# A change to a kernel

A Trainium2 kernel in raw Bass. Each change is traced through the code before it is run; then its result is given, and at the end why.

## The inputs

From the reference program:

~~~python
D_MODEL = 1024
BATCH = 1
SEQ = 512
DEPTH = 1
DEC_BATCH = 1
DEC_SEQ = 2048
PAST_LEN = 128
N_MEM = 256
BRANCH_W = 512
N_BRANCH = 3
EPS = 1e-6
GLA_HEADS = 4
GLA_DK = 64
GLA_DV = 128
GLA_RANK = 16
GLA_TAU = 16.0
GLA_CHUNK = 64
GLA_Q = GLA_HEADS * GLA_DK
GLA_V = GLA_HEADS * GLA_DV
DIFF_HEADS = 4
DIFF_HD = 64
DIFF_DV = 2 * DIFF_HD
DIFF_QK = DIFF_HEADS * 2 * DIFF_HD
DIFF_V = DIFF_HEADS * DIFF_DV
Q_BLOCK = 128
CROSS_HEADS = 4
CROSS_HD = 128
CROSS_Q = CROSS_HEADS * CROSS_HD
SPLITS = (GLA_Q, GLA_Q, GLA_V, 2 * GLA_RANK, BRANCH_W,
          DIFF_QK, DIFF_QK, DIFF_V, BRANCH_W,
          CROSS_Q, BRANCH_W, N_BRANCH * D_MODEL)
IN_COLS = GLA_Q * 2 + GLA_V + 2 * GLA_RANK + BRANCH_W + DIFF_QK * 2 + DIFF_V + BRANCH_W + CROSS_Q + BRANCH_W + N_BRANCH * D_MODEL
kernel_name = "hybrid_gla_diffattn_memxattn_encoder"
_drawn_inputs = setup_inputs
def setup_inputs(seed: int = 0) -> dict:
    key = jax.random.key(seed)
    ks = jax.random.split(key, 17)
    f32 = jnp.float32
    nrm = lambda k, s: jax.random.normal(k, s, f32)
    return {
        "x_prompt": nrm(ks[0], (BATCH, SEQ, D_MODEL)),
        "x_sample": nrm(ks[1], (DEC_BATCH, DEC_SEQ, D_MODEL)),
        "mem_prompt": nrm(ks[2], (BATCH, N_MEM, D_MODEL)),
        "mem_sample": nrm(ks[3], (DEC_BATCH, N_MEM, D_MODEL)),
        "norm_g": 1.0 + 0.02 * nrm(ks[4], (DEPTH, D_MODEL)),
        "w_in": nrm(ks[5], (DEPTH, D_MODEL, IN_COLS)) * D_MODEL ** -0.5,
        "gla_gate_w2": nrm(ks[6], (DEPTH, 2, GLA_RANK, GLA_Q)) * GLA_RANK ** -0.5,
        "gla_gate_b": 0.1 * nrm(ks[7], (DEPTH, 2, GLA_Q)),
        "gla_norm_g": 1.0 + 0.02 * nrm(ks[8], (DEPTH, GLA_DV)),
        "diff_lambda": 0.1 * nrm(ks[9], (DEPTH, 4, DIFF_HD)),
        "diff_norm_g": 1.0 + 0.02 * nrm(ks[10], (DEPTH, DIFF_DV)),
        "mem_norm_g": 1.0 + 0.02 * nrm(ks[11], (DEPTH, D_MODEL)),
        "w_mem_kv": nrm(ks[12], (DEPTH, D_MODEL, 2 * CROSS_Q)) * D_MODEL ** -0.5,
        "w_branch": nrm(ks[13], (DEPTH, N_BRANCH, BRANCH_W, D_MODEL)) * BRANCH_W ** -0.5,
        "w_out": nrm(ks[14], (DEPTH, D_MODEL, D_MODEL)) * D_MODEL ** -0.5,
        "final_norm_g": 1.0 + 0.02 * nrm(ks[15], (D_MODEL,)),
    }
def setup_inputs(seed=0):
    import zlib
    import numpy as np
    out = dict(_drawn_inputs(seed))
    spreads = {}
    factors = {'norm_g': 3.57,
     'gla_gate_b': 4.502,
     'gla_norm_g': 8.0,
     'diff_lambda': 8.0,
     'diff_norm_g': 8.0,
     'mem_norm_g': 8.0,
     'final_norm_g': 2.859}
    for name, (base, spread) in spreads.items():
        noise = np.random.default_rng([zlib.crc32(name.encode()), seed]).standard_normal(out[name].shape)
        drawn = base * np.exp(spread * noise) if base else spread * noise
        out[name] = __import__('jax').numpy.asarray(drawn.astype(out[name].dtype))
    for name, factor in factors.items():
        out[name] = (out[name] * factor).astype(out[name].dtype)
    return out
~~~

## The kernel

This version passes the check below. Parts that the changes do not touch are left out, as marked.

~~~python
import concourse.bass as bass
from concourse import mybir
from contextlib import ExitStack
import numpy as np
FP32 = mybir.dt.float32
FP32R = mybir.dt.float32r
I32 = mybir.dt.int32
ALU = mybir.AluOpType
ACT = mybir.ActivationFunctionType
AXX = mybir.AxisListType.X
P = 128
D = 1024
KT = D // P
SEQS = (512, 2048)
TOK = sum(SEQS)
# ... lines 16 to 18 left out
CH = 512
EPS = 1e-6
LAMBDA_INIT = 0.2
H = 4
GK = 64
GV = 128
RANK = 16
TAU = 16.0
W = 512
N_FEAT = 16
# ... lines 29 to 32 left out
LEVELS = (64, 32, 16, 8, 4, 2, 1)
class Mem:
    def __init__(self, nc, ctx, phase):
        self.nc, self.ctx, self.phase = nc, ctx, phase
        self.allocated = []
    def sb(self, name, shape, dtype=FP32):
        return self.ctx.enter_context(self.nc.sbuf_tensor(f"{self.phase}_{name}", shape, dtype))
    def ps(self, name, shape):
        return self.ctx.enter_context(self.nc.psum_tensor(f"{self.phase}_{name}", shape, FP32))
    def sem(self, name):
        s = self.nc.alloc_semaphore(f"{self.phase}_{name}")
        self.allocated.append(s)
        return s
# ... lines 46 to 51 left out
    def sems(self, name, n):
        return [self.sem(f"{name}{i}") for i in range(n)]
# ... lines 54 to 57 left out
class Chain:
    def __init__(self, engine, semaphore, base=0):
        self.engine, self.semaphore, self.base, self.n = engine, semaphore, base, 0
# ... lines 61 to 68 left out
    for _ in range(3):
# ... lines 70 to 76 left out
def phase_norm(nc, x_all, gains, ident_dram, hT_hi, hT_lo):
    with ExitStack() as ctx:
        m = Mem(nc, ctx, "norm")
        B = 2
# ... lines 81 to 84 left out
        ident = m.sb("ident", [P, P])
# ... lines 86 to 99 left out
        block = m.block()
# ... lines 101 to 104 left out
        def _(sp):
            sp.dma_start(gain[:, :, :], gains).then_inc(consts_in, 16)
            sp.dma_start(ident[:, :], ident_dram).then_inc(consts_in, 16)
            with sp.Fori(0, n) as i:
                for b in range(B):
                    sp.wait_ge(normed, i * B)
                    sp.dma_start(x[:, b, :], rows(x_all, i * (B * P) + b * P, P)).then_inc(x_in[b], 16)
# ... lines 112 to 131 left out
        def _(dve):
            dve.wait_ge(consts_in, 32)
            for g, (i0, i1) in enumerate(((0, n_x), (n_x, n))):
                with dve.Fori(i0, i1) as i:
                    for b in range(B):
# ... lines 137 to 145 left out
                        for j in range(2):
                            half = slice(4 * j, 4 * j + 4)
# ... lines 148 to 151 left out
        def _(pe):
            pe.wait_ge(consts_in, 32)
            with pe.Fori(0, n) as i:
                for b in range(B):
                    pe.wait_ge(normed, i * B + (b + 1))
                    pe.wait_ge(lo_ready, i * B)
                    for k in range(KT):
                        done = pe.transpose(tp[:, b, k // 4, (k % 4) * P:(k % 4 + 1) * P], xn[:, b, k * P:(k + 1) * P], ident[:, :])
                    done.then_inc(transposed, 1)
def phase_project(nc, name, hT_hi, hT_lo, first_token, n_chunks, w_stream, n_stream, w_narrow, w_values, featT, narrowT, values):
    with ExitStack() as ctx:
        m = Mem(nc, ctx, name)
        NV, NN = len(w_values), len(w_narrow)
        SLOTS, BANKS, TT, COLS = 2, 4, CH // P, W // P
# ... lines 166 to 181 left out
        stored = m.sems("stored", SLOTS)
        block = m.block()
        def resident_piece(u):
# ... lines 185 to 187 left out
            cols = slice(c * P, (c + 1) * P)
# ... lines 189 to 195 left out
        def _(sp):
# ... lines 197 to 200 left out
            with sp.Fori(0, n_chunks) as c:
                sp.wait_ge(unit_done, c * per)
                for k in range(KT):
                    cols = bass.ds(c * CH + first_token, CH)
# ... lines 205 to 223 left out
        def _(pool):
            for u in range(n_split):
                _, hi, lo = resident_piece(u)
                pool.wait_ge(hi_split, u + 1)
                pool.tensor_tensor(lo, raw[:, u % SLOTS], hi, ALU.subtract).then_inc(lo_split, 1)
            with pool.Fori(0, n_chunks) as c:
                with pool.Fori(0, n_stream // SLOTS) as i:
                    for s in range(SLOTS):
                        pool.wait_ge(hi_split, c * n_stream + i * SLOTS + (n_split + s + 1))
                        pool.tensor_tensor(w_lo[:, s], raw[:, raw_slot[s]], w_hi[:, s], ALU.subtract).then_inc(lo_split, 1)
        @block.tensor
        def _(pe):
            with pe.Fori(0, n_chunks) as c:
                for u in range(n_resident):
# ... lines 238 to 242 left out
                    for k in range(KT):
# ... lines 244 to 247 left out
                        else:
                            v, t = divmod(u - NN, TT)
                            tok = slice(t * P, (t + 1) * P)
# ... lines 251 to 263 left out
        def _(act):
            act.preload_act_table(ACT.Exp)
            with act.Fori(0, n_chunks) as c:
                for u in range(n_resident):
# ... lines 268 to 277 left out
                    act.dma_start(dst, out[:, s]).then_inc(stored[s], 16)
                with act.Fori(0, n_stream // BANKS) as i:
                    for b in range(BANKS):
# ... lines 281 to 283 left out
                        act.wait_ge(stored[s], c * (16 * out_per[s]) + i * (16 * BANKS // SLOTS) + 16 * (out_before[s] + b // SLOTS))
                        act.activation(out[:, s], acc[:, (n_resident + b) % BANKS], ACT.Copy).then_inc(evacuated, 1)
                        act.wait_ge(evacuated, unit)
                        dst = featT[bass.ds(i * BANKS + b, 1), :, bass.ds(c * CH, CH)].rearrange("o p t -> p (o t)")
                        act.dma_start(dst, out[:, s]).then_inc(stored[s], 16)
            for s in range(SLOTS):
                act.wait_ge(stored[s], n_chunks * 16 * out_per[s])
def phase_decay(nc, narrowT, w2, L_hi, L_lo):
    with ExitStack() as ctx:
        m = Mem(nc, ctx, "decay")
        B, N2 = 4, 2 * H * GK
        K = 2 * RANK + 1
# ... lines 296 to 302 left out
        glr_in = m.sems("glr_in", B)
# ... lines 304 to 308 left out
        stored = m.sems("stored", B)
        block = m.block()
        n = TOK // P // B
        @block.sync
        def _(sp):
            sp.dma_start(weights[:, :], w2).then_inc(weights_in, 16)
            with sp.Fori(0, n) as i:
                for b in range(B):
                    sp.wait_ge(logits_ready, i * B)
                    sp.dma_start(glr[0:K - 1, b], narrowT[0:K - 1, bass.ds(i * (B * P) + b * P, P)]).then_inc(glr_in[b], 16)
                for b in range(B):
                    dst = bass.ds(i * (B * P) + b * P, P)
                    sp.wait_ge(lo_ready, i * B + (b + 1))
                    sp.dma_start(L_hi[dst, :], hi[:, b].bitcast(FP32)).then_inc(stored[b], 16)
                    sp.dma_start(L_lo[dst, :], lo[:, b].bitcast(FP32)).then_inc(stored[b], 16)
            for b in range(B):
                sp.wait_ge(stored[b], n * 32)
        @block.tensor
        def _(pe):
            pe.wait_ge(weights_in, 16)
            pe.wait_ge(ones_ready, 1)
            with pe.Fori(0, n) as i:
                for b in range(B):
                    pe.wait_ge(glr_in[b], i * 16 + 16)
                    pe.wait_ge(L_ready, i * B)
                    pe.matmul(logits[:, b], glr[:, b], weights[:, :], start=True, stop=True).then_inc(logits_ready, 1)
        @block.scalar
        def _(act):
            act.preload_act_table_set("natural_log_exp_and_others")
            with act.Fori(0, n) as i:
                for b in range(B):
                    step = Chain(act, act_steps, i * (3 * B) + 3 * b)
                    act.wait_ge(logits_ready, i * B + (b + 1))
                    step(act.activation(mag[:, b], logits[:, b], ACT.Abs))
                    step(act.activation(expo[:, b], mag[:, b], ACT.Exp, scale=-1.0))
                    act.wait_ge(L_ready, i * B)
                    step(act.activation(log[:, b], expo[:, b], ACT.Ln, bias=1.0))
        @block.vector
        def _(dve):
            dve.memset(glr[K - 1:K, :, :], 1.0).then_inc(ones_ready, 1)
            with dve.Fori(0, n) as i:
                for b in range(B):
                    dve.wait_ge(act_steps, i * (3 * B) + (3 * b + 3))
                    dve.wait_ge(stored[b], i * 32)
                    dve.scalar_tensor_tensor(L[:, b], logits[:, b], 0.0, log[:, b], ALU.min, ALU.subtract).then_inc(L_ready, 1)
                    dve.wait_ge(L_ready, i * B + (b + 1))
                    dve.tensor_copy(hi[:, b], L[:, b]).then_inc(hi_ready, 1)
                    dve.wait_ge(hi_ready, i * B + (b + 1))
                    dve.tensor_tensor(lo[:, b], L[:, b], hi[:, b], ALU.subtract).then_inc(lo_ready, 1)
N_TYPES = len(LEVELS) + 2
LAST, INTER = 0, N_TYPES - 1
def gla_matrices():
    sums = np.zeros((2, P, N_TYPES, P), np.float32)
    pairs = np.zeros((2, len(LEVELS), P, P), np.int32)
    s, x = np.meshgrid(np.arange(P), np.arange(P), indexing="ij")
    sums[0, :, LAST], sums[0, :, INTER] = s > x, s <= x
    for n, half in enumerate(LEVELS):
        block, odd = x // half, (x // half) % 2 == 1
        sums[0, :, 1 + n] = np.where(odd, (block * half <= s) & (s <= x), (x < s) & (s < (block + 1) * half))
        pairs[0, n] = odd & (s // half == block - 1)
    sums[1] = sums[0, ::-1, :, ::-1]
    pairs[1] = pairs[0, :, ::-1, ::-1]
    picked = np.zeros((P, 2, len(LEVELS), P // 2), np.int32)
    for d in range(2):
        for n, half in enumerate(LEVELS):
            picked[:, d, n] = pairs[d, n].reshape(P, P // (2 * half), 2, half)[:, :, 1 - d].reshape(P, P // 2)
    return np.ascontiguousarray(sums.transpose(1, 0, 2, 3)), picked
def queries(ap, n, d):
    half = LEVELS[n]
    if len(ap.shape) == 2:
        return ap.rearrange("p (n two m) -> p n two m", two=2, m=half)[:, :, 1 - d, :]
    return ap.rearrange("p h (n two m) -> p h n two m", two=2, m=half)[:, :, :, 1 - d, :]
def phase_gla_forward(nc, featT, L_hi_dram, L_lo_dram, v_dram, sums_dram, picked_dram, diag_dram, ident_dram,
                      o_dram, qb_dram, kb_dram, decb_dram):
    with ExitStack() as ctx:
        m = Mem(nc, ctx, "glaf")
        S, PAIRS, NL = 2, H // 2, len(LEVELS)
        GROUP = 3
        LG = 4
        qk = m.sb("qk", [P, S, 4, P])
        L_hi, L_lo = (m.sb(f"L_{s}", [P, S, 2, PAIRS, P], FP32R) for s in ("hi", "lo"))
        v = m.sb("v", [P, S, H, GV])
        sums_raw = m.sb("sums_raw", [P, 2, N_TYPES * P])
        sums = m.sb("sums", [P, 2, N_TYPES * P], FP32R)
        picked = m.sb("picked", [P, 2, NL, P // 2], I32)
# ... lines 394 to 420 stand in the diff
        o_ready = m.sem("o_ready")
# ... lines 422 to 588 stand in the diff
        S, PAIRS = 2, H // 2
        qb = m.sb("qb", [P, S, PAIRS, P])
        kb = m.sb("kb", [P, S, PAIRS, P])
        dec = m.sb("dec", [P, S, PAIRS])
        v = m.sb("v", [P, S, H, GV])
        o = m.sb("o", [P, S, H * GV])
        total = m.sb("total", [P, H, GV])
        sq = m.sb("sq", [P, H, GV])
        normed_o = m.sb("normed_o", [P, S, H, GV])
        gain = m.sb("gain", [P, GV])
        ident = m.sb("ident", [P, P])
        stat = m.sb("stat", [P, 4, H])
        state = m.sb("state", [P, PAIRS, GV])
        out = m.sb("out", [P, S, H, P])
        o_ps = m.ps("o_ps", [P, S, 2, 512])
        d_ps = m.ps("d_ps", [P, S, 512])
        t_ps = m.ps("t_ps", [P, S, H, P])
        consts_in = m.sem("consts_in")
        tile_in = m.sems("tile_in", S)
        loads_started = m.sem("loads_started")
        o_done = m.sem("o_done")
        delta_done = m.sem("delta_done")
        cleared = m.sem("cleared")
        state_ready = m.sem("state_ready")
        steps = m.sem("steps")
        normed = m.sem("normed")
        turned = m.sem("turned")
        copied = m.sem("copied")
        stored = m.sems("stored", S)
        block = m.block()
        STEPS = 4 + RSQRT_STEPS
        GROUPS = [(0, SEQS[0] // P, 0), (SEQS[0] // P, TOK // P, SEQS[0])]
        def groups(engine, body):
            for group, (j0, j1, first) in enumerate(GROUPS):
                with engine.Fori(0, (j1 - j0) // S) as i:
                    for b in range(S):
                        t0 = engine.snap((first + (j1 - j0 - 1 - b) * P) - i * (S * P))
                        body(i * S + (j0 + b), i + j0 // S, b, group, t0)
        @block.sync
        def _(sp):
            sp.dma_start(gain[:, :], gain_dram).then_inc(consts_in, 16)
            sp.dma_start(ident[:, :], ident_dram).then_inc(consts_in, 16)
            def load(n, i, b, group, t0):
                sp.wait_ge(normed, i * S)
                sp.wait_ge(state_ready, i * S)
                sp.sem_inc(loads_started, 1)
                tok = bass.ds(t0, P)
                sp.dma_start(qb[:, b].rearrange("p a t -> p (a t)"), qb_dram[tok, :]).then_inc(tile_in[b], 16)
                sp.dma_start(kb[:, b].rearrange("p a t -> p (a t)"), kb_dram[tok, :]).then_inc(tile_in[b], 16)
                sp.dma_start(dec[:, b], decb_dram[tok, :]).then_inc(tile_in[b], 16)
                sp.dma_start(v[:, b].rearrange("p h v -> p (h v)"), v_dram[tok, :]).then_inc(tile_in[b], 16)
                sp.dma_start(o[:, b], o_dram[tok, :]).then_inc(tile_in[b], 16)
            groups(sp, load)
        @block.tensor
        def _(pe):
            pe.wait_ge(consts_in, 32)
            def tile(n, i, b, group, t0):
                pe.wait_ge(tile_in[b], i * 80 + 80)
                pe.wait_ge(cleared, group + 1)
                pe.wait_ge(state_ready, n)
                pe.wait_ge(normed, i * S)
                for h in range(H):
                    r = slice(GK * (h % 2), GK * (h % 2 + 1))
                    done = pe.matmul(o_ps[:, b, h % 2, h // 2 * GV:(h // 2 + 1) * GV], qb[r, b, h // 2], state[r, h // 2], start=True, stop=True)
                done.then_inc(o_done, 1)
# ... lines 654 to 656 left out
                done.then_inc(delta_done, 1)
# ... lines 658 to 661 left out
                done.then_inc(turned, 1)
            groups(pe, tile)
        @block.vector
        def _(dve):
            dve.wait_ge(consts_in, 32)
            dve.tensor_scalar(gain[:, :], gain[:, :], GK ** -0.5, None, ALU.mult).then_inc(steps, 1)
            def tile(n, i, b, group, t0):
                dve.wait_ge(o_done, n + 1)
                dve.wait_ge(delta_done, n + 1)
                for a in range(PAIRS):
                    done = dve.scalar_tensor_tensor(state[:, a], state[:, a], dec[:, b, a:a + 1], d_ps[:, b, a * GV:(a + 1) * GV], ALU.mult, ALU.add)
                done.then_inc(state_ready, 1)
# ... lines 674 to 682 left out
                dve.wait_ge(turned, i * S)
# ... lines 684 to 686 left out
            for group, (j0, j1, first) in enumerate(GROUPS):
                if group:
                    dve.wait_ge(o_done, j0)
                    dve.wait_ge(state_ready, j0)
                dve.memset(state[:, :, :], 0.0).then_inc(cleared, 1)
                dve.wait_ge(cleared, group + 1)
# ... lines 693 to 696 left out
        def _(act):
            act.preload_act_table(ACT.Exp)
            def tile(n, i, b, group, t0):
                act.wait_ge(turned, n + 1)
                act.wait_ge(stored[b], i * 16)
                act.activation(out[:, b].rearrange("p h t -> p (h t)"), t_ps[:, b].rearrange("p h t -> p (h t)"), ACT.Copy).then_inc(copied, 1)
                act.wait_ge(copied, n + 1)
                act.dma_start(oT[0:H, :, bass.ds(t0, P)].rearrange("h p t -> p h t"), out[:, b]).then_inc(stored[b], 16)
            groups(act, tile)
            for b in range(S):
                act.wait_ge(stored[b], TOK // P // S * 16)
def phase_diff(nc, name, featT, v_dram, first, T, alibi_dram, slopes_dram, lambda_dram, ident_dram, o_dram):
    with ExitStack() as ctx:
        m = Mem(nc, ctx, name)
        S, HD, G, LAG = 2, 64, 4, 5
        nq, half = T // P, min(T, 1024)
# ... lines 713 to 732 left out
        ident = m.sb("ident", [P, P])
        stat = m.sb("stat", [P, S, 10])
        MAX, NEG_MAX, SUM, RATIO = 0, 4, 6, 8
# ... lines 736 to 739 left out
        t_ps = m.ps("t_ps", [P, 2, G * P])
        oT_ps = m.ps("oT_ps", [P, G * P])
        o_ps = m.ps("o_ps", [P, G, P])
        consts_in = m.sem("consts_in")
        cleared = m.sem("cleared")
        k_in, k_hi_ready, k_ready = (m.sem(f"k_{s}") for s in ("in", "hi_ready", "ready"))
        v_in, v_hi_ready, v_ready = (m.sem(f"v_{s}") for s in ("in", "hi_ready", "ready"))
# ... lines 747 to 759 left out
        turned = m.sem("turned")
# ... lines 761 to 767 left out
        stored = m.sems("stored", 2)
        sp_passed, act_passed, dve_passed, pool_passed = (m.sem(f"{e}_passed") for e in ("sp", "act", "dve", "pool"))
# ... lines 770 to 772 left out
        block = m.block()
        class Unit:
            def __init__(self, c, u):
# ... lines 776 to 790 left out
        def turns(engine, body):
            with engine.Fori(0, BODIES) as c:
                for u in range(U):
                    body(Unit(c, u), True)
            for u in range(LAG):
                body(Unit(BODIES, u), False)
        def slot(u, c):
# ... lines 798 to 832 left out
        def _(pool):
# ... lines 834 to 844 left out
            def turn(u, has_scores):
# ... lines 846 to 857 left out
        def _(pe):
# ... lines 859 to 864 left out
            def scores(u, b):
                i, cols = keys(b)
# ... lines 867 to 899 left out
            def turn(u, has_scores):
# ... lines 901 to 918 left out
        def _(act):
# ... lines 920 to 930 left out
            def exponentials(u, b):
                i, cols = keys(b)
                s, h = (u.old_slot, u.old_h) if i else (u.slot, u.h)
                act.wait_ge(max_ready, u.n * 2 + (1 - i))
                act.sem_inc(act_passed, 1)
                act.activation(p[:, s, i, cols], p[:, s, i, cols], ACT.Exp, bias=stat[:, s, NEG_MAX + i:NEG_MAX + i + 1],
                               scale=one(slopes, h + 1)[:, 1:2], accum_out=parts[:, s, i, b % halves:b % halves + 1]).then_inc(p_ready, 1)
# ... lines 938 to 1081 left out
def phase_cross(nc, featT, kT_dram, v_dram, ident_dram, o_dram):
    with ExitStack() as ctx:
        m = Mem(nc, ctx, "cross")
        S, HD = 2, P
# ... lines 1086 to 1093 left out
        ident = m.sb("ident", [P, P])
# ... lines 1095 to 1097 left out
        t_ps = m.ps("t_ps", [P, 2, 2, 512])
        o_ps = m.ps("o_ps", [P, S, H, HD])
# ... lines 1100 to 1106 left out
        turned = m.sem("turned")
# ... lines 1108 to 1110 left out
        stored = m.sems("stored", S)
        block = m.block()
        GROUPS = [(g, j0 // S, j1 // S) for g, (j0, j1) in enumerate([(0, SEQS[0] // P), (SEQS[0] // P, TOK // P)])]
# ... lines 1114 to 1119 left out
        def _(sp):
            sp.dma_start(ident[:, :], ident_dram).then_inc(consts_in, 16)
            for g in range(2):
                rows_of = slice(g * N_MEM, (g + 1) * N_MEM)
                sp.dma_start(kT[:, g], kT_dram[:, :, rows_of].rearrange("h p s -> p h s")).then_inc(consts_in, 16)
                sp.dma_start(v[:, g], v_dram[rows_of, :].rearrange("(n p) v -> p n v", p=P)).then_inc(consts_in, 16)
            def load(n, i, b, g):
                sp.wait_ge(scores_done, i * S)
                sp.dma_start(q[:, b], featT[CQ_BLOCK:CQ_BLOCK + H, :, bass.ds(n * P, P)].rearrange("h p t -> p h t")).then_inc(q_in[b], 16)
            tiles(sp, load)
# ... lines 1130 to 1187 left out
def phase_heads(nc, diff_o, cross_o, gains_dram, ident_dram, oT):
    with ExitStack() as ctx:
        m = Mem(nc, ctx, "heads")
        S, NO = 2, 2
# ... lines 1192 to 1194 left out
        ident = m.sb("ident", [P, P])
        stat = m.sb("stat", [P, 4, H])
        out = m.sb("out", [P, S, NO, H * P])
        t_ps = m.ps("t_ps", [P, S, NO, H * P])
# ... lines 1199 to 1202 left out
        turned = m.sem("turned")
        copied = m.sem("copied")
        stored = m.sems("stored", S)
        block = m.block()
# ... lines 1207 to 1209 left out
        def _(sp):
            sp.dma_start(gain[:, :], gains_dram).then_inc(consts_in, 16)
            sp.dma_start(ident[:, :], ident_dram).then_inc(consts_in, 16)
            for g, (t0, t1) in enumerate(((0, SEQS[0]), (SEQS[0], TOK))):
                heads = diff_o[g][2 * CH:, :].rearrange("(h t) v -> t h v", h=H)
                with sp.Fori(0, (t1 - t0) // P // S) as i:
                    for b in range(S):
                        sp.wait_ge(turned, i * S + t0 // P)
                        sp.dma_start(o[:, b, 0], heads[bass.ds(i * (S * P) + b * P, P)]).then_inc(o_in[b], 16)
                        sp.dma_start(o[:, b, 1].rearrange("p h v -> p (h v)"), cross_o[bass.ds(i * (S * P) + (b * P + t0), P), :]).then_inc(o_in[b], 16)
# ... lines 1220 to 1262 left out
def phase_merge(nc, x_all, hT_hi, hT_lo, oT, w_z, w_gb, w_o, final_gain, ident_dram, y):
    with ExitStack() as ctx:
        m = Mem(nc, ctx, "merge")
        S, NZ, NG, NO, NB, WT = 2, 12, 24, KT, 3, W // P
# ... lines 1267 to 1281 left out
        ident = m.sb("ident", [P, P])
# ... lines 1283 to 1299 left out
        turned = m.sem("turned")
# ... lines 1301 to 1303 left out
        block = m.block()
# ... lines 1305 to 1356 left out
        def split_hi(act, c, n, s, kt, free=True):
# ... lines 1358 to 1407 left out
        def _(pool):
            def low(c, n, s, kt):
                pool.wait_ge(hi_split, c * UNITS + n + 1)
                pool.tensor_tensor(w_lo[:, s, 0:kt], raw[:, s, 0:kt], w_hi[:, s, 0:kt], ALU.subtract).then_inc(lo_split, 1)
            with pool.Fori(0, NC) as c:
                for first, count, kt in ((0, NZ, KT), (NZ, NG, RAW), (COMB, NO, KT)):
                    with pool.Fori(0, count // S) as i:
                        for s in range(S):
                            low(c, i * S + (first + s), s, kt)
# ... lines 1417 to 1516 left out
    featT, glrT = scratch("featT", N_FEAT, P, TOK), scratch("glrT", P, TOK)
    memkT, mem_v = scratch("memkT", H, P, MEM), scratch("mem_v", MEM, W)
    gla_v, diff_v = scratch("gla_v", TOK, W), scratch("diff_v", TOK, W)
    L_hi, L_lo = scratch("L_hi", TOK, W), scratch("L_lo", TOK, W)
# ... lines 1521 to 1552 left out
    sums, picked = gla_matrices()
# ... lines 1554 to 1591 left out
~~~

## The check

Each version is built for the chip and then run in the instruction-level simulator with its race detector on. The run must end, and the outputs must be finite and agree with the reference within bounds. A version can fail by a data race, a semaphore race, a deadlock, NaN or inf, wrong values, a read of memory that it has not written, or a refusal by the build. The simulator fills memory that was never written with NaN and refuses most reads of bytes that still belong to an earlier tile.

## Change 1, to the kernel above

~~~diff
--- before.py
+++ after.py
@@ -394,27 +394,27 @@
         diag = m.sb("diag", [P, P])
         ident = m.sb("ident", [P, P])
         X = m.sb("X", [P, 2, PAIRS, N_TYPES, P])
-        Q = m.sb("Q", [P, 2, PAIRS, N_TYPES - 1, P])
-        K = m.sb("K", [P, 2, PAIRS, N_TYPES - 1, P])
+        Q = m.sb("Q", [P, S, 2, PAIRS, N_TYPES - 1, P])
+        K = m.sb("K", [P, S, 2, PAIRS, N_TYPES - 1, P])
         k_tok = m.sb("k_tok", [P, 2, PAIRS, P])
-        att = m.sb("att", [P, 2, PAIRS, P])
+        att = m.sb("att", [P, S, 2, PAIRS, P])
         o = m.sb("o", [P, S, H * GV])
         state = m.sb("state", [P, PAIRS, GV])
-        z_ps = m.ps("z_ps", [P, 3, 512])
-        att_ps = m.ps("att_ps", [P, 2, LG, PAIRS, P // 2])
-        o_ps = m.ps("o_ps", [P, 2, 512])
-        td_ps = m.ps("td_ps", [P, 2, PAIRS, P])
-        t_ps, d_ps = td_ps[:, 0], td_ps[:, 1]
+        dec = m.sb("dec", [P, S, 2, PAIRS])
+        z_ps = m.ps("z_ps", [P, 2, 512])
+        att_ps = m.ps("att_ps", [P, 2, 2, LG, PAIRS, P // 2])
+        otd_ps = m.ps("otd_ps", [P, 2, 2, PAIRS, P])
+        o_ps, d_ps, t_ps = otd_ps[:, :, 0], otd_ps[:, 0, 1], otd_ps[:, 1, 1]
         consts_in = m.sem("consts_in")
-        loads_started = m.sem("loads_started")
         sums_ready = m.sem("sums_ready")
         qk_in, L_in, v_in = (m.sems(n, S) for n in ("qk_in", "L_in", "v_in"))
         z_done = m.sem("z_done")
         x_ready = m.sem("x_ready")
-        mixed = m.sem("mixed")
+        dec_ready = m.sem("dec_ready")
+        q_mixed = m.sem("q_mixed")
+        k_mixed = m.sem("k_mixed")
         pairs_done = m.sem("pairs_done")
         picked_done = m.sem("picked_done")
-        picks_started = m.sem("picks_started")
         turned = m.sem("turned")
         k_ready = m.sem("k_ready")
         o_done = m.sem("o_done")
@@ -422,167 +422,272 @@
         delta_done = m.sem("delta_done")
         state_ready = m.sem("state_ready")
         cleared = m.sem("cleared")
-        stored = m.sems("stored", S)
-        back_stored = m.sem("back_stored")
-        dec = m.sb("dec", [P, PAIRS])
-        dec_ready = m.sem("dec_ready")
+        stored, qb_stored, dec_stored = (m.sems(n, S) for n in ("stored", "qb_stored", "dec_stored"))
+        kb_stored = m.sem("kb_stored")
+        sp_passed, dve_passed, pool_passed = (m.sem(f"{e}_passed") for e in ("sp", "dve", "pool"))
         block = m.block()
-        Z, NGR = 2 * PAIRS, -(-NL // LG)
-        PG, PK = 1 + 2 * NGR, 1 + 2 * NL
-        TILES = [(0, SEQS[0] // P), (SEQS[0] // P, TOK // P)]
+        N, Z, ZU = TOK // P, 2 * PAIRS, 2 * PAIRS * (N_TYPES // GROUP)
+        E, PICKED0, X0 = 1 + 2 * NL, 4, 1
+        GROUPS = ((0, 1, 2), (3, 4, 5, 6), (7, 8, 9, 10), (11, 12, 13, 14))
+        NG = len(GROUPS)
+        second = SEQS[0] // P
+        class Tile:
+            def __init__(self, i, c):
+                self.n, self.b, self.turn = i * S + c, c % S, i + c // S
+        def turns(engine, body, first_too=True):
+            body(Tile(0, 0), Tile(0, 1), None, False)
+            for i0, i1 in ((0, second // S - 1), (second // S - 1, second // S), (second // S, N // S - 1)):
+                with engine.Fori(i0, i1) as i:
+                    for c in (1, 2):
+                        body(Tile(i, c), Tile(i, c + 1), Tile(i, c - 1), i1 == second // S and c == 2)
+            body(Tile(0, N - 1), None, Tile(0, N - 2), False)
+        def place(e):
+            g = next(g for g, events in enumerate(GROUPS) if e in events)
+            return g % 2, (e + 1 if g == 0 else e - GROUPS[g][0])
         @block.sync
         def _(sp):
             for dst, src in ((sums_raw, sums_dram), (picked, picked_dram), (diag, diag_dram), (ident, ident_dram)):
                 sp.dma_start(dst[tuple(slice(None) for _ in dst.shape)], src).then_inc(consts_in, 16)
-            with sp.Fori(0, TOK // P // S) as i:
-                for b in range(S):
-                    sp.wait_ge(delta_done, i * S)
-                    sp.sem_inc(loads_started, 1)
-                    tok = bass.ds(i * (S * P) + b * P, P)
-                    sp.dma_start(L_hi[:, b].rearrange("p d a c -> p (d a c)").bitcast(FP32), L_hi_dram[tok, :]).then_inc(L_in[b], 16)
-                    sp.dma_start(L_lo[:, b].rearrange("p d a c -> p (d a c)").bitcast(FP32), L_lo_dram[tok, :]).then_inc(L_in[b], 16)
-                    sp.dma_start(qk[:, b], featT[0:4, :, tok].rearrange("n p t -> p n t")).then_inc(qk_in[b], 16)
-                    sp.dma_start(v[:, b].rearrange("p h v -> p (h v)"), v_dram[tok, :]).then_inc(v_in[b], 16)
+            def load(t, free):
+                tok = bass.ds(t.n * P, P)
+                if free:
+                    sp.wait_ge(z_done, (t.n - 1) * ZU)
+                    sp.sem_inc(sp_passed, 1)
+                sp.dma_start(L_hi[:, t.b].rearrange("p d a c -> p (d a c)").bitcast(FP32), L_hi_dram[tok, :]).then_inc(L_in[t.b], 16)
+                sp.dma_start(L_lo[:, t.b].rearrange("p d a c -> p (d a c)").bitcast(FP32), L_lo_dram[tok, :]).then_inc(L_in[t.b], 16)
+                if free:
+                    sp.wait_ge(pairs_done, (t.n - 2) * NG + 3)
+                    sp.sem_inc(sp_passed, 1)
+                sp.dma_start(qk[:, t.b], featT[0:4, :, tok].rearrange("n p t -> p n t")).then_inc(qk_in[t.b], 16)
+                if free:
+                    sp.wait_ge(delta_done, t.n - 1)
+                    sp.sem_inc(sp_passed, 1)
+                sp.dma_start(v[:, t.b].rearrange("p h v -> p (h v)"), v_dram[tok, :]).then_inc(v_in[t.b], 16)
+            for c in range(S):
+                load(Tile(0, c), False)
+            with sp.Fori(0, N // S - 1) as i:
+                for c in range(S):
+                    load(Tile(i, S + c), True)
         @block.tensor
         def _(pe):
             pe.wait_ge(consts_in, 64)
             pe.wait_ge(sums_ready, 1)
-            def tile(j, i, b, group):
-                pe.wait_ge(L_in[b], i * 32 + 32)
-                for d in range(2):
-                    for a in range(PAIRS):
-                        pe.wait_ge(x_ready, j * Z + (d * PAIRS + a))
-                        for g in range(N_TYPES // GROUP):
-                            cols = slice(g * GROUP * P, (g + 1) * GROUP * P)
-                            for n, half in enumerate((L_hi, L_lo)):
-                                done = pe.matmul(z_ps[:, g, 0:GROUP * P], half[:, b, d, a], sums[:, d, cols],
-                                                 start=n == 0, stop=n == 1)
-                        done.then_inc(z_done, 1)
-                pe.wait_ge(qk_in[b], i * 16 + 16)
-                pe.wait_ge(picked_done, j * PK)
+            def decay_sums(t, k):
+                d, a, c = k // (ZU // 2), k // 3 % PAIRS, k % 3
+                if k == 0:
+                    pe.wait_ge(L_in[t.b], t.turn * 32 + 32)
+                pe.wait_ge(x_ready, t.n * ZU + (k - 1 + X0))
+                for n, half in enumerate((L_hi, L_lo)):
+                    done = pe.matmul(z_ps[:, k % 2, 0:GROUP * P], half[:, t.b, d, a], sums[:, d, c * GROUP * P:(c + 1) * GROUP * P],
+                                     start=n == 0, stop=n == 1)
+                done.then_inc(z_done, 1)
+            def pairs(t, e):
+                bank, slot = place(e)
+                if e == 0:
+                    pe.wait_ge(qk_in[t.b], t.turn * 16 + 16)
+                if e in (1, 1 + NL):
+                    pe.wait_ge(q_mixed, t.n * Z + (PAIRS if e == 1 else Z))
+                    pe.wait_ge(k_mixed, t.n * Z + (PAIRS if e == 1 else Z))
+                for n, events in enumerate(GROUPS):
+                    if e == events[0]:
+                        pe.wait_ge(picked_done, t.n * E + (PICKED0 + (GROUPS[n - 2][-1] + 1 - (E if n < 2 else 0))))
                 for h in range(H):
                     r = slice(GK * (h % 2), GK * (h % 2 + 1))
-                    done = pe.matmul(att_ps[:, h % 2, h // 2].rearrange("p a t -> p (a t)"),
-                                     qk[r, b, PAIRS + h // 2], qk[r, b, h // 2], start=True, stop=True)
-                done.then_inc(pairs_done, 1)
-                for d in range(2):
-                    pe.wait_ge(mixed, j * Z + (d + 1) * PAIRS)
-                    for g in range(NGR):
-                        pe.wait_ge(picked_done, j * PK + (1 + d * NL + LG * g))
-                        for n in range(LG * g, min(LG * g + LG, NL)):
-                            for h in range(H):
-                                r = slice(GK * (h % 2), GK * (h % 2 + 1))
-                                done = pe.matmul(att_ps[:, h % 2, n % LG, h // 2], K[r, d, h // 2, 1 + n],
-                                                 queries(Q[r, d, h // 2, n], n, d), start=True, stop=True)
-                        done.then_inc(pairs_done, 1)
-                    pe.wait_ge(k_ready, j * 2 + d)
-                    pe.wait_ge(state_ready, j)
-                    for a in range(PAIRS):
-                        done = pe.transpose(t_ps[:, a], K[:, d, a, LAST], ident[:, :])
-                    done.then_inc(turned, 1)
-                pe.wait_ge(v_in[b], i * 16 + 16)
-                pe.wait_ge(picked_done, j * PK + PK)
+                    if e == 0:
+                        done = pe.matmul(att_ps[:, bank, h % 2, 0:PAIRS].rearrange("p l a t -> p l (a t)")[:, h // 2],
+                                         qk[r, t.b, PAIRS + h // 2], qk[r, t.b, h // 2], start=True, stop=True)
+                    else:
+                        d, n = divmod(e - 1, NL)
+                        done = pe.matmul(att_ps[:, bank, h % 2, slot, h // 2], K[r, t.b, d, h // 2, 1 + n],
+                                         queries(Q[r, t.b, d, h // 2, n], n, d), start=True, stop=True)
+                if any(e == events[-1] for events in GROUPS):
+                    done.then_inc(pairs_done, 1)
+            def turn_keys(t, d):
+                pe.wait_ge(k_ready, t.n * 2 + d)
+                pe.wait_ge(o_ready, t.n)
+                for a in range(PAIRS):
+                    done = pe.transpose(t_ps[:, a], K[:, t.b, d, a, LAST], ident[:, :])
+                done.then_inc(turned, 1)
+            def output(t, group):
+                pe.wait_ge(v_in[t.b], t.turn * 16 + 16)
+                pe.wait_ge(picked_done, t.n * E + (E + PICKED0))
                 pe.wait_ge(cleared, group + 1)
-                pe.wait_ge(state_ready, j)
-                pe.wait_ge(o_ready, j)
+                pe.wait_ge(state_ready, t.n)
+                pe.wait_ge(o_ready, t.n)
+                pe.wait_ge(k_ready, t.n * 2 + 2)
                 for h in range(H):
                     r = slice(GK * (h % 2), GK * (h % 2 + 1))
-                    cols = slice(h // 2 * GV, (h // 2 + 1) * GV)
-                    pe.matmul(o_ps[:, h % 2, cols], att[:, h % 2, h // 2], v[:, b, h], start=True, stop=False)
-                    done = pe.matmul(o_ps[:, h % 2, cols], Q[r, 0, h // 2, INTER - 1], state[r, h // 2], start=False, stop=True)
+                    pe.matmul(o_ps[:, h % 2, h // 2], att[:, t.b, h % 2, h // 2], v[:, t.b, h], start=True, stop=False)
+                    done = pe.matmul(o_ps[:, h % 2, h // 2], Q[r, t.b, 0, h // 2, INTER - 1], state[r, h // 2], start=False, stop=True)
                 done.then_inc(o_done, 1)
-                pe.wait_ge(k_ready, j * 2 + 2)
                 for h in range(H):
                     r = slice(GK * (h % 2), GK * (h % 2 + 1))
-                    done = pe.matmul(d_ps[r, h // 2], k_tok[:, 0, h // 2, r], v[:, b, h], start=True, stop=True)
+                    done = pe.matmul(d_ps[r, h // 2], k_tok[:, 0, h // 2, r], v[:, t.b, h], start=True, stop=True)
                 done.then_inc(delta_done, 1)
-            for group, (j0, j1) in enumerate(TILES):
-                with pe.Fori(j0 // S, j1 // S) as i:
-                    for b in range(S):
-                        j = i * S + b
-                        tile(j, i, b, group)
+            group = [0]
+            def turn(t, behind, before, new_group):
+                for e in range(E):
+                    if behind and e < ZU:
+                        decay_sums(behind, e)
+                    pairs(t, e)
+                    if e == GROUPS[0][-1]:
+                        if before:
+                            output(before, group[0])
+                        group[0] += new_group
+                    if e == GROUPS[1][-1]:
+                        turn_keys(t, 0)
+                turn_keys(t, 1)
+            for k in range(ZU):
+                decay_sums(Tile(0, 0), k)
+            turns(pe, turn)
+            output(Tile(0, N - 1), 1)
         @block.scalar
         def _(act):
             act.preload_act_table(ACT.Exp)
-            with act.Fori(0, TOK // P // S) as i:
-                for b in range(S):
-                    j = i * S + b
-                    for d in range(2):
-                        for a in range(PAIRS):
-                            act.wait_ge(z_done, j * Z + (d * PAIRS + a + 1))
-                            if d == 0 and a == 0:
-                                act.wait_ge(mixed, j * Z)
-                                act.wait_ge(state_ready, j)
-                            if d == 1 and a == 0:
-                                act.wait_ge(back_stored, j * 48)
-                            act.activation(X[:, d, a].rearrange("p (g t) x -> p g (t x)", g=3), z_ps[:, :, 0:GROUP * P], ACT.Exp,
-                                           scale=1.0 / TAU).then_inc(x_ready, 1)
-                    act.wait_ge(x_ready, j * Z + Z)
-                    act.activation(dec[:, :], X[:, 1, :, INTER, 0], ACT.Copy).then_inc(dec_ready, 1)
-                    for d in range(2):
-                        act.wait_ge(turned, j * 2 + (d + 1))
-                        if d == 0:
-                            act.wait_ge(delta_done, j)
-                        act.activation(k_tok[:, d].rearrange("p a s -> p (a s)"), t_ps.rearrange("p a s -> p (a s)"), ACT.Copy).then_inc(k_ready, 1)
-                    act.wait_ge(k_ready, j * 2 + 2)
-                    tok = bass.ds(i * (S * P) + b * P, P)
-                    act.dma_start(kb_dram[tok, :], k_tok[:, 1].rearrange("p a s -> p (a s)")).then_inc(back_stored, 16)
-                    act.wait_ge(mixed, j * Z + Z)
-                    act.dma_start(qb_dram[tok, :].rearrange("p (a t) -> p a t", a=PAIRS), Q[:, 1, :, INTER - 1]).then_inc(back_stored, 16)
-                    act.wait_ge(dec_ready, j + 1)
-                    act.dma_start(decb_dram[tok, :], dec[:, :]).then_inc(back_stored, 16)
-                    act.wait_ge(o_done, j + 1)
-                    act.wait_ge(stored[b], i * 16)
-                    act.activation(o[:, b].rearrange("p (a z v) -> p z a v", z=2, v=GV),
-                                   o_ps[:, :, 0:PAIRS * GV].rearrange("p z (a v) -> p z a v", v=GV), ACT.Copy).then_inc(o_ready, 1)
-                    act.wait_ge(o_ready, j + 1)
-                    act.dma_start(o_dram[tok, :], o[:, b]).then_inc(stored[b], 16)
+            act.sem_inc(x_ready, X0)
+            def exponentials(t, k):
+                d, a, c = k // (ZU // 2), k // 3 % PAIRS, k % 3
+                act.wait_ge(z_done, t.n * ZU + (k + 1))
+                if c == 0 and (not isinstance(t.n, int) or t.n):
+                    act.wait_ge(q_mixed, (t.n - 1) * Z + (k // 3 + 1))
+                    act.wait_ge(k_mixed, (t.n - 1) * Z + (k // 3 + 1))
+                    act.wait_ge(dec_ready, t.n)
+                act.activation(X[:, d, a, c * GROUP:(c + 1) * GROUP].rearrange("p t x -> p (t x)"), z_ps[:, k % 2, 0:GROUP * P], ACT.Exp,
+                               scale=1.0 / TAU).then_inc(x_ready, 1)
+            def whole_decays(t):
+                act.wait_ge(x_ready, t.n * ZU + (ZU + X0))
+                if not isinstance(t.n, int) or t.n >= S:
+                    act.wait_ge(state_ready, t.n - 1)
+                act.wait_ge(dec_stored[t.b], t.turn * 16)
+                act.activation(dec[:, t.b, 0], X[:, 0, :, INTER, P - 1], ACT.Copy)
+                act.activation(dec[:, t.b, 1], X[:, 1, :, INTER, 0], ACT.Copy).then_inc(dec_ready, 1)
+            def store_backward(t):
+                act.wait_ge(q_mixed, t.n * Z + Z)
+                tok = bass.ds(t.n * P, P)
+                act.dma_start(qb_dram[tok, :].rearrange("p (a t) -> p a t", a=PAIRS), Q[:, t.b, 1, :, INTER - 1]).then_inc(qb_stored[t.b], 16)
+                act.wait_ge(dec_ready, t.n + 1)
+                act.dma_start(decb_dram[tok, :], dec[:, t.b, 1]).then_inc(dec_stored[t.b], 16)
+            def take_keys(t, d):
+                act.wait_ge(turned, t.n * 2 + (d + 1))
+                if d == 0:
+                    act.wait_ge(delta_done, t.n)
+                else:
+                    act.wait_ge(kb_stored, t.n * 16)
+                act.activation(k_tok[:, d].rearrange("p a s -> p (a s)"), t_ps.rearrange("p a s -> p (a s)"), ACT.Copy).then_inc(k_ready, 1)
+            def store_keys(t):
+                act.wait_ge(k_ready, t.n * 2 + 2)
+                act.dma_start(kb_dram[bass.ds(t.n * P, P), :], k_tok[:, 1].rearrange("p a s -> p (a s)")).then_inc(kb_stored, 16)
+            def output(t):
+                act.wait_ge(o_done, t.n + 1)
+                act.wait_ge(state_ready, t.n + 1)
+                act.wait_ge(stored[t.b], t.turn * 16)
+                act.activation(o[:, t.b].rearrange("p (a z v) -> p z a v", z=2, v=GV), o_ps, ACT.Copy).then_inc(o_ready, 1)
+                act.wait_ge(o_ready, t.n + 1)
+                act.dma_start(o_dram[bass.ds(t.n * P, P), :], o[:, t.b]).then_inc(stored[t.b], 16)
+            def turn(t, behind, before, new_group):
+                def exponentials_behind(part):
+                    for k in range(3 * part, 3 * part + 3):
+                        if behind:
+                            exponentials(behind, k)
+                store_backward(t)
+                exponentials_behind(0)
+                if before:
+                    output(before)
+                exponentials_behind(1)
+                take_keys(t, 0)
+                exponentials_behind(2)
+                exponentials_behind(3)
+                if behind:
+                    whole_decays(behind)
+                take_keys(t, 1)
+                store_keys(t)
+            for k in range(ZU):
+                exponentials(Tile(0, 0), k)
+            whole_decays(Tile(0, 0))
+            turns(act, turn)
+            output(Tile(0, N - 1))
+            act.wait_ge(kb_stored, N * 16)
             for b in range(S):
-                act.wait_ge(stored[b], TOK // P // S * 16)
-            act.wait_ge(back_stored, TOK // P * 48)
+                for s in (stored, qb_stored, dec_stored):
+                    act.wait_ge(s[b], N // S * 16)
+        def mix_waits(engine, t, k):
+            engine.wait_ge(x_ready, t.n * ZU + (3 * k + 3 + X0))
+            if k == 0:
+                engine.wait_ge(qk_in[t.b], t.turn * 16 + 16)
+                if not isinstance(t.n, int) or t.n >= S:
+                    engine.wait_ge(o_done, t.n - 1)
+        @block.gpsimd
+        def _(pool):
+            def mix(t, k):
+                d, a = divmod(k, PAIRS)
+                mix_waits(pool, t, k)
+                pool.sem_inc(pool_passed, 1)
+                pool.tensor_tensor(K[:, t.b, d, a], X[:, d, a, 0:N_TYPES - 1],
+                                   qk[:, t.b, PAIRS + a].unsqueeze(1).broadcast_to([P, N_TYPES - 1, P]), ALU.mult).then_inc(k_mixed, 1)
+            def turn(t, behind, before, new_group):
+                if behind:
+                    for k in range(Z):
+                        mix(behind, k)
+            for k in range(Z):
+                mix(Tile(0, 0), k)
+            turns(pool, turn)
         @block.vector
         def _(dve):
             dve.wait_ge(consts_in, 64)
             dve.tensor_copy(sums[:, :, :], sums_raw[:, :, :]).then_inc(sums_ready, 1)
-            for group, (j0, j1) in enumerate(TILES):
-                if group:
-                    dve.wait_ge(o_done, j0)
-                    dve.wait_ge(state_ready, j0)
-                dve.memset(state[:, :, :], 0.0).then_inc(cleared, 1)
-                dve.wait_ge(cleared, group + 1)
-                with dve.Fori(j0 // S, j1 // S) as i:
-                    for b in range(S):
-                        j = i * S + b
-                        dve.wait_ge(qk_in[b], i * 16 + 16)
-                        dve.wait_ge(o_done, j)
-                        for d in range(2):
-                            for a in range(PAIRS):
-                                if d == 1 and a == 0:
-                                    dve.wait_ge(back_stored, j * 48)
-                                dve.wait_ge(x_ready, j * Z + (d * PAIRS + a + 1))
-                                shape = [P, N_TYPES - 1, P]
-                                dve.tensor_tensor(K[:, d, a], X[:, d, a, 0:N_TYPES - 1],
-                                                  qk[:, b, PAIRS + a].unsqueeze(1).broadcast_to(shape), ALU.mult)
-                                dve.tensor_tensor(Q[:, d, a], X[:, d, a, 1:N_TYPES],
-                                                  qk[:, b, a].unsqueeze(1).broadcast_to(shape), ALU.mult).then_inc(mixed, 1)
-                            if d == 0:
-                                dve.wait_ge(pairs_done, j * PG + 1)
-                                dve.tensor_tensor(att[:, :, :, :], att_ps[:, :, 0:PAIRS].rearrange("p z l a t -> p z l (a t)"),
-                                                  diag[:, :].unsqueeze(1).unsqueeze(1).broadcast_to([P, 2, PAIRS, P]), ALU.mult).then_inc(picked_done, 1)
-                            for n in range(NL):
-                                dve.wait_ge(picked_done, j * PK + (1 + d * NL + n))
-                                dve.wait_ge(pairs_done, j * PG + (1 + d * NGR + n // LG + 1))
-                                dve.sem_inc(picks_started, 1)
-                                half = LEVELS[n]
-                                shape = [P, H, P // 2 // half, half]
-                                dve.copy_predicated(queries(att[:, :, :, :].rearrange("p z a t -> p (z a) t"), n, d),
-                                                    picked[:, d, n].rearrange("p (n m) -> p n m", m=half).unsqueeze(1).broadcast_to(shape),
-                                                    att_ps[:, :, n % LG].rearrange("p z a (n m) -> p z a n m", m=half)).then_inc(picked_done, 1)
-                        dve.wait_ge(delta_done, j + 1)
-                        dve.wait_ge(o_done, j + 1)
-                        for a in range(PAIRS):
-                            done = dve.scalar_tensor_tensor(state[:, a], state[:, a], X[:, 0, a, INTER, P - 1:P], d_ps[:, a], ALU.mult, ALU.add)
-                        done.then_inc(state_ready, 1)
+            dve.sem_inc(picked_done, PICKED0)
+            dve.memset(state[:, :, :], 0.0).then_inc(cleared, 1)
+            def mix(t, k):
+                d, a = divmod(k, PAIRS)
+                mix_waits(dve, t, k)
+                if k == PAIRS:
+                    dve.wait_ge(qb_stored[t.b], t.turn * 16)
+                dve.sem_inc(dve_passed, 1)
+                dve.tensor_tensor(Q[:, t.b, d, a], X[:, d, a, 1:N_TYPES],
+                                  qk[:, t.b, a].unsqueeze(1).broadcast_to([P, N_TYPES - 1, P]), ALU.mult).then_inc(q_mixed, 1)
+            def take_diagonal(t):
+                dve.wait_ge(pairs_done, t.n * NG + 1)
+                if not isinstance(t.n, int) or t.n >= S:
+                    dve.wait_ge(o_done, t.n - 1)
+                dve.sem_inc(dve_passed, 1)
+                dve.tensor_tensor(att[:, t.b], att_ps[:, 0, :, 0:PAIRS].rearrange("p z l a t -> p z l (a t)"),
+                                  diag[:, :].unsqueeze(1).unsqueeze(1).broadcast_to([P, 2, PAIRS, P]), ALU.mult).then_inc(picked_done, 1)
+            def pick(t, e):
+                d, n = divmod(e - 1, NL)
+                bank, slot = place(e)
+                dve.wait_ge(picked_done, t.n * E + (e + PICKED0))
+                dve.wait_ge(pairs_done, t.n * NG + (1 + next(g for g in range(NG) if e in GROUPS[g])))
+                dve.sem_inc(dve_passed, 1)
+                half = LEVELS[n]
+                dve.copy_predicated(queries(att[:, t.b].rearrange("p z a t -> p (z a) t"), n, d),
+                                    picked[:, d, n].rearrange("p (n m) -> p n m", m=half).unsqueeze(1).broadcast_to([P, H, P // 2 // half, half]),
+                                    att_ps[:, bank, :, slot].rearrange("p z a (n m) -> p z a n m", m=half)).then_inc(picked_done, 1)
+            def advance(t, new_group):
+                dve.wait_ge(delta_done, t.n + 1)
+                dve.wait_ge(o_done, t.n + 1)
+                dve.wait_ge(dec_ready, t.n + 1)
+                dve.wait_ge(state_ready, t.n)
+                for a in range(PAIRS):
+                    done = dve.scalar_tensor_tensor(state[:, a], state[:, a], dec[:, t.b, 0, a:a + 1], d_ps[:, a], ALU.mult, ALU.add)
+                done.then_inc(state_ready, 1)
+                if new_group:
+                    dve.wait_ge(state_ready, t.n + 1)
+                    dve.memset(state[:, :, :], 0.0).then_inc(cleared, 1)
+            def turn(t, behind, before, new_group):
+                def mix_behind(k):
+                    if behind:
+                        mix(behind, k)
+                take_diagonal(t)
+                for n, events in enumerate(GROUPS):
+                    for e in events:
+                        if e:
+                            pick(t, e)
+                    if n == 0 and before:
+                        advance(before, new_group)
+                    mix_behind(n)
+            for k in range(Z):
+                mix(Tile(0, 0), k)
+            turns(dve, turn)
 def phase_gla_backward(nc, v_dram, o_dram, qb_dram, kb_dram, decb_dram, gain_dram, ident_dram, oT):
     with ExitStack() as ctx:
         m = Mem(nc, ctx, "glab")
~~~

### Trace

1. Hunks in the diff's order.
   - Allocation: `Q`, `K`, `att` gain a slot axis `S`; `dec` becomes `[P, S, 2, PAIRS]`. `z_ps` shrinks to 2 banks, `att_ps` grows, and `otd_ps` is cut into `o_ps`, `d_ps`, `t_ps`.
   - Semaphores: `mixed` splits into `q_mixed` and `k_mixed`; `back_stored` splits into `qb_stored`, `dec_stored`, `kb_stored`.
   - Helpers: `Tile`, `turns` and `place` skew the loop by one tile.
   - Sync: loads are gated by `z_done`, `pairs_done` and `delta_done`.
   - PE: `decay_sums` of the next tile, `pairs` of this one, `output` of the previous one.
   - ACT: the same skew, with `dec` taken from `X`.
   - Pool: now makes `K`.
   - DVE: makes `Q`, the picks, and `advance`.

2. Space. PSUM per partition: `z_ps` is 2 × 2 KiB, `att_ps` is 2·2·4·2·64 fp32 = 8 KiB, and `otd_ps` is 2·2·2·128 fp32 = 4 KiB. The sum is 16 KiB, exactly 8 banks. `Q` and `K` grow from 16 KiB to 32 KiB each; with `X` at 18 KiB and two `sums` arrays at 9 KiB each, the phase stays far under the limit. Pool reads only SBUF (`X`, `qk`) and writes `K`, so its operands are legal.

3. Loop coverage. `second` is 4 and `N` is 20. The ranges are i = 0, i = 1 and i = 2..8, each with c = 1, 2, giving t = 1, 2; 3, 4; 5..18. The ends add t = 0 and t = 19. `Tile(0, 19)` has slot 1 and turn 9, as needed. `new_group` is true only at t = 4, where `before` is tile 3. PE calls `output(3)` with group 0, then `group[0]` becomes 1, so tile 4 waits for `cleared` 2. That closes the group boundary.

4. Do the `att_ps` bank waits count properly? `picked_done` starts at 4.
   - Group 0 of tile t waits for t·15 + 4 + (11 − 15) = t·15, meaning event 10 of the previous tile has been picked. That is the last use of bank set 0.
   - Group 1 waits for t·15 + 4, all of the previous tile.
   - Group 2 waits for t·15 + 7, and group 3 for t·15 + 11.
   
   Event 0 occupies slots 0 and 1, and events 1 and 2 occupy slots 2 and 3. `pairs_done` is raised only at the end of a group, so DVE never reads a set that PE is filling. Closed.

5. `z_ps` uses bank `k % 2`. PE waits for `x_ready` ≥ 12t + k; with the offset `X0 = 1`, exponentials through k − 2 are complete. For t = 0, k = 2 this is `x_ready` 2, one exponential. Closed by `pe.wait_ge(x_ready, t.n * ZU + (k - 1 + X0))`.

6. `otd_ps` shares banks: bank 0 holds half of `o_ps` and `d_ps`, bank 1 holds the other half and `t_ps`. The Trainium skill's PSUM page says that two engines on one bank and quadrant collide even when the columns differ.
   - ACT reading `o_ps` against DVE reading `d_ps`: `output` on ACT waits `state_ready` ≥ n + 1, after `advance(n)`.
   - PE transposing into `t_ps` against ACT reading `o_ps`: `pe.wait_ge(o_ready, t.n)`.
   - PE writing `o_ps` against ACT reading `t_ps`: `pe.wait_ge(k_ready, t.n * 2 + 2)`.
   
   Accumulation groups finish before the next `start=True` in their bank. No collision appears, but ACT's `output` now depends on `advance` of the same tile.

7. Input reuse. `qk` of tile n waits for `pairs_done` ≥ 4(n − 2) + 3. Group 2 contains event 8, for which PE waited on all four `q_mixed` and `k_mixed` of tile n − 2, so every reader is finished. `L` waits for all 12 sums of n − 2; `v` waits for `delta_done` n − 1. Each load follows the consumers' earlier waits on the same slot semaphore.

8. Reuse of `X`, `Q`, `K`, `dec`. `exponentials` at c = 0 waits for both mixes of the previous tile and for `dec_ready`. `mix_waits` needs `o_done` ≥ n − 1, which means `output(n − 2)` has read the slot; that comes after the transposes, and the skill's TensorE page says matmuls complete in program order. The `Q` store is covered by `qb_stored[t.b]`. `dec` is guarded by `state_ready` ≥ n − 1 and `dec_stored`. The unsignalled first `dec` copy precedes the signalled one on ACT, whose queue is strict FIFO by the PSUM page.

9. Does a middle turn, t = 5, progress? PE finishes events 0..2, then `output(4)`. DVE takes the diagonal and picks 1 and 2, then runs `advance(4)`, raising `state_ready` to 5. ACT `output(4)` waits for `o_done` 5 and `state_ready` 5, both met. `o_ready` becomes 5, so PE's `turn_keys(5, 0)` proceeds. ACT then runs parts 1 to 3 and `take_keys`. No cycle here.

10. Last trips. In the turn of t = 19, `before` is tile 18.
    - PE runs `output(18)`.
    - DVE runs `advance(18)`, taking `state_ready` to 19.
    - ACT runs `output(18)`, waiting for 19, which is met.
    
    After `turns`, PE calls `output(Tile(0, N - 1), 1)`. Its waits are `state_ready` 19, `o_ready` 19, `k_ready` 40 and `picked_done` 304 = 4 + 300, all reachable.

11. Can ACT's closing `output(Tile(0, N - 1))` pass? It executes `act.wait_ge(state_ready, t.n + 1)` with t.n = 19, so it needs 20. The only increment of this phase's `state_ready` is `done.then_inc(state_ready, 1)` in `advance`, once per call. `advance` is called only under `if n == 0 and before`. `before` is None at t = 0, then covers tiles 0..18: 19 calls. DVE's body ends with `turns(dve, turn)`, with no closing `advance(Tile(0, N - 1), ...)`; the next line begins `phase_gla_backward`. The `memset` raises `cleared`, not `state_ready`. The value stops at 19 and ACT waits for ever.

12. Weighing. Banks, slots and input counts close, and nothing on the way to tile 19 is seen to race. The unmet wait does not depend on the schedule: ACT holds at `state_ready` ≥ 20 after all other engines of the phase have run out, and the last `o_dram` store is never issued. The forecast is a hang at the tail of the forward GLA phase.

Verdict before the run: it deadlocks (chance of passing: 3 in 100).

### Result

The version deadlocked.

~~~text
DeadlockException: Deadlock detected!
simulate(): machine quiescent with 5 timeline(s) still parked — deadlock:
  The program has branches, so an instruction said to be still to come may never run.
  Core 0: ACT is stuck at I-3913 (EventSemaphore, just before kernel.py:584): glaf_state_ready (Sem120) is 19 and must be >= 20. Everything found on this core that adds to it has run; DVE I-4823 (TensorScalarPtr, kernel.py:671) is the last in program order.
  Core 0: DVE is stuck at I-4882 (EventSemaphore, just after kernel.py:662): barrier_Pool_Activation_PE_DVE_SP_release (Sem97) is 0 and must be >= 1. PL I-4887 (EventSemaphore, just before kernel.py:48) would add 4, but comes 1 instruction after I-4886, where PL is stuck; 13 more instructions would add to it.
  Core 0: SP is stuck at I-4884 (EventSemaphore): barrier_Pool_Activation_PE_DVE_SP_release (Sem97) is 0 and must be >= 1. PL I-4887 (EventSemaphore, just before kernel.py:48) would add 4, but comes 1 instruction after I-4886, where PL is stuck; 13 more instructions would add to it.
  Core 0: PE is stuck at I-4880 (EventSemaphore, just after kernel.py:525): barrier_Pool_Activation_PE_DVE_SP_release (Sem97) is 0 and must be >= 1. PL I-4887 (EventSemaphore, just before kernel.py:48) would add 4, but comes 1 instruction after I-4886, where PL is stuck; 13 more instructions would add to it.
  ... the rest is left out
~~~

## Trying a fix

Step 11 found this fault: ACT at I-3913 holds `glaf_state_ready` 19 against 20, and DVE I-4823 was its last adder. A repair can supply the missing `advance` for tile 19; keeping ACT's wait preserves the bank guard that step 6 describes.

~~~diff
--- before.py
+++ after.py
@@ -689,4 +689,5 @@
                 mix(Tile(0, 0), k)
             turns(dve, turn)
+            advance(Tile(0, N - 1), False)
 def phase_gla_backward(nc, v_dram, o_dram, qb_dram, kb_dram, decb_dram, gain_dram, ident_dram, oT):
     with ExitStack() as ctx:
~~~

The added call waits for `delta_done` 20, `o_done` 20, `dec_ready` 20 and `state_ready` 19. PE's closing `output` and the `whole_decays` of tile 19 supply the first three without needing this call, so no cycle arises. It then raises `state_ready` to 20. No space is added, and nothing reads the final state. The remaining risk is a fault in a later phase or in the values, which the hang hid. Chance of passing: 92 in 100.

The patched version passed the check.

The run confirms that tile 19's `advance` releases ACT's closing wait and that the check finds no later fault behind it; the patched version was not run on a chip. The patch cures the fault and gives up no part of the change. It computes a last `state` that nothing reads. ACT's closing `output` would be another place: with no such call no DVE read of `d_ps` remains there. But its `state_ready` wait could not simply be left out; a wait for `delta_done` ≥ 20 would have to replace it. PE raises `o_done` before its matmuls into `d_ps`, which share bank 0 with the half of `o_ps` that ACT reads.

## Why change 1 failed

The rule is in the code: ACT's `output` asks for one `advance` per tile, so the skewed DVE loop needs a closing call just as PE and ACT have one.

Before the change, DVE advanced the state inside its loop for each of the 20 tiles, and ACT needed at most 19.

A chip would hang too: the Trainium skill's page on debugging hangs lists unsatisfiable semaphore waits as a cause.

The trace in hindsight. The forecast was right, by the true cause. Step 11 decided it, and the message confirms both of its numbers. Step 10's values for the last turn recount correctly: `k_ready` 40, `picked_done` 304 and `state_ready` 19.

The result settles that the wait is reached and unmet. The patched version's pass shows that the simulator found no race in the skew and slots closed in steps 4 to 9. Nothing here was run on a chip. No step of the verdict rested on left-out lines.

To carry over. When a loop is skewed so that each turn handles the previous tile, list the closing call for the last tile on every engine that does work for the previous tile in its turns, and count the increments of each semaphore against the largest value that a closing wait asks for.
